# A change to a kernel

A Trainium2 kernel in raw Bass. Each change is traced through the code before it is run; then its result is given, and at the end why.

## The inputs

From the reference program:

~~~python
D_MODEL = 1024
BATCH = 1
SEQ = 512
DEPTH = 2
CHUNK = 64
N_META = 16
N_MIXERS = 2
D_FF = 4 * D_MODEL
EPS = 1e-6
M_HEADS = 8
M_DQK = D_MODEL // (2 * M_HEADS)
M_DV = D_MODEL // M_HEADS
M_QK = M_HEADS * M_DQK
M_V = M_HEADS * M_DV
M_IN = 2 * M_QK + 2 * M_V + 2 * M_HEADS
M_CHUNK = 64
A_HEADS = 8
A_DH = D_MODEL // (2 * A_HEADS)
A_DV = 2 * A_DH
Q_BLOCK = 128
SUBLN_EPS = 1e-5
N_MLSTM = (DEPTH + 1) // 2
N_DIFF = DEPTH // 2
kernel_name = "hybrid_mlstm_diffattn_stream_encoder"
_drawn_inputs = setup_inputs
def setup_inputs(seed: int = 0) -> dict:
    key = jax.random.key(seed)
    ks = jax.random.split(key, 16)
    nrm = jax.random.normal
    f32 = jnp.float32
    x = nrm(ks[0], (BATCH, SEQ, D_MODEL), f32)
    meta_tokens = nrm(ks[1], (N_META, D_MODEL), f32)
    norm_gains = 1.0 + 0.02 * nrm(ks[2], (DEPTH, 2, D_MODEL), f32)
    mlstm_w_in = nrm(ks[3], (N_MLSTM, D_MODEL, M_IN), f32) * D_MODEL ** -0.5
    ig_bias = 0.1 * nrm(ks[4], (N_MLSTM, M_HEADS), f32)
    fg_bias = jnp.linspace(3.0, 6.0, M_HEADS, dtype=f32)[None, :] + 0.1 * nrm(ks[5], (N_MLSTM, M_HEADS), f32)
    mlstm_b_gate = jnp.concatenate([ig_bias, fg_bias], axis=-1)
    mlstm_head_gain = 1.0 + 0.02 * nrm(ks[6], (N_MLSTM, M_V), f32)
    mlstm_w_out = nrm(ks[7], (N_MLSTM, M_V, D_MODEL), f32) * M_V ** -0.5
    diff_w_in = nrm(ks[8], (N_DIFF, D_MODEL, 3 * D_MODEL), f32) * D_MODEL ** -0.5
    diff_lambda = 0.1 * nrm(ks[9], (N_DIFF, 4, A_DH), f32)
    diff_head_gain = 1.0 + 0.02 * nrm(ks[10], (N_DIFF, A_HEADS * A_DV), f32)
    diff_w_out = nrm(ks[11], (N_DIFF, A_HEADS * A_DV, D_MODEL), f32) * (A_HEADS * A_DV) ** -0.5
    mlp_w_up = nrm(ks[12], (DEPTH, D_MODEL, D_FF), f32) * D_MODEL ** -0.5
    mlp_w_down = nrm(ks[13], (DEPTH, D_FF, D_MODEL), f32) * D_FF ** -0.5
    final_gain = 1.0 + 0.02 * nrm(ks[14], (D_MODEL,), f32)
    return {"x": x, "meta_tokens": meta_tokens, "norm_gains": norm_gains,
            "mlstm_w_in": mlstm_w_in, "mlstm_b_gate": mlstm_b_gate,
            "mlstm_head_gain": mlstm_head_gain, "mlstm_w_out": mlstm_w_out,
            "diff_w_in": diff_w_in, "diff_lambda": diff_lambda,
            "diff_head_gain": diff_head_gain, "diff_w_out": diff_w_out,
            "mlp_w_up": mlp_w_up, "mlp_w_down": mlp_w_down, "final_gain": final_gain}
def setup_inputs(seed=0):
    import zlib
    import numpy as np
    out = dict(_drawn_inputs(seed))
    spreads = {}
    factors = {'mlstm_head_gain': 5.08, 'diff_lambda': 8.0, 'diff_head_gain': 7.245, 'final_gain': 2.853}
    for name, (base, spread) in spreads.items():
        noise = np.random.default_rng([zlib.crc32(name.encode()), seed]).standard_normal(out[name].shape)
        drawn = base * np.exp(spread * noise) if base else spread * noise
        out[name] = __import__('jax').numpy.asarray(drawn.astype(out[name].dtype))
    for name, factor in factors.items():
        out[name] = (out[name] * factor).astype(out[name].dtype)
    return out
~~~

## The kernel

This version passes the check below. Parts that the changes do not touch are left out, as marked.

~~~python
from contextlib import ExitStack
import math
import concourse.bass as bass
from concourse import mybir
ALU = mybir.AluOpType
ACT = mybir.ActivationFunctionType
AX = mybir.AxisListType
F32 = mybir.dt.float32
F32R = mybir.dt.float32r
BF16 = mybir.dt.bfloat16
ds = bass.ds
P = 128
D = 1024
NMETA = 16
X = 512
T = NMETA + X
HALF = T // 2
CB = D // P
FF = 4096
GROUPS = FF // D
HEADS = 8
DQK = 64
GATE_COL = 3072
FG_ROW = 32
# ... lines 25 to 37 left out
U_END = 192
ALL = [(0, HALF), (HALF, HALF)]
SEQ = [(NMETA, X)]
B_SUM = 6
# ... lines 42 to 46 left out
          (2, 256, 528, B_S0 + 3, 0), (4, 512, 528, B_S0 + 3, 272)]
DCOL = [sum(q[2] - q[1] for q in PIECES[:n]) for n in range(len(PIECES) + 1)]
DW = DCOL[-1]
D_FULL = DCOL[-2]
# ... lines 51 to 56 stand in the diff
def wait(eng, sem, value):
    if not isinstance(value, int) or value > 0:
        eng.wait_ge(sem, value)
def heads_loop(eng, lead, step, tail=1):
    pairs = (HEADS - 1 - lead) // 2
# ... lines 62 to 70 left out
def program(nc, a, out):
    with ExitStack() as ctx:
        cursor = [(nc.sbuf_base + 63) // 64 * 64]
        limit = nc.sbuf_usable_end
        def place(name, shape, dt, where, end):
            size = 2 if dt == BF16 else 4
            for n in shape[1:]:
                size *= n
            size = (size + 31) // 32 * 32
            assert where[0] + size <= end, (name, where[0] + size - end)
            t = nc.alloc_sbuf_tensor_at(name, shape, dt, offset=where[0])
            where[0] += size
            return t
        def new(name, shape, dt=F32):
            return place(name, shape, dt, cursor, limit)
        h = new("h", [P, CB, T])
        y_at = cursor[0]
        yh = new("yh", [P, CB, T], F32R)
        yl = new("yl", [P, CB, T], F32R)
        y_end = a_at = cursor[0]
        ah = new("ah", [P, CB, T], F32R)
        al = new("al", [P, CB, T], F32R)
# ... lines 93 to 95 left out
        raw = new("raw", [P, RAW, CB, 2 * P])
        tbuf = new("tbuf", [P, T])
        abuf = new("abuf", [P, T])
        acc = new("acc", [P, T])
        rb = new("rb", [P, T])
        ident = new("ident", [P, P])
# ... lines 102 to 109 stand in the diff
        bias_f = new("bias_f", [64, 1])
        stat = new("stat", [P, 2, 8])
        lam = new("lam", [P, 8])
        ucol = new("ucol", [P, 5, HEADS])
        neg_row = new("neg_row", [1, P], BF16)
        one_row = new("one_row", [1, 64], BF16)
        lamv = new("lamv", [P, 4, DQK])
        arena = cursor[0]
        w0 = [arena]
        xin = place("xin", [P, 4, D], F32, w0, limit)
        meta_in = place("meta_in", [NMETA, D], F32, w0, limit)
        w0 = [arena]
        qkf, vf0, nf = (place(n, [P, T], F32, w0, limit) for n in ("qkf", "vf0", "nf"))
        ks, qhs, qls, vth0, of, mbc, nmbc, dmat = (
# ... lines 124 to 127 left out
        w0 = [a_at]
        gx, gabs, gexp, gln, glf, gone = (place(n, [64, T], F32, w0, a_end)
                                          for n in ("gx", "gabs", "gexp", "gln", "glf", "gone"))
        gi, gb, gu, gm, gnm = (place(n, [HEADS, T], F32, w0, a_end) for n in ("gi", "gb", "gu", "gm", "gnm"))
# ... lines 132 to 134 left out
        w0 = [arena]
# ... lines 136 to 139 left out
        khs = [[place(f"khs{par}{c}", [P, T], F32R, w0, limit) for c in range(2)] for par in range(2)]
        kls = [[place(f"kls{par}{c}", [P, T], F32R, w0, limit) for c in range(2)] for par in range(2)]
        vth1 = [place(f"vth1{par}", [P, 5, P], F32, w0, limit) for par in range(2)]
        att = place("att", [P, 4, X], F32, w0, limit)
        att_meta = place("att_meta", [NMETA, X], F32, w0, limit)
        attn = place("attn", [P, 4, T], F32, w0, limit)
# ... lines 146 to 155 stand in the diff
            return ctx.enter_context(nc.semaphore(name))
        def sems(names):
            return [sem(n) for n in names.split()]
# ... lines 159 to 165 stand in the diff
        split_hi, split_lo, unit_done, evac = sems("split_hi split_lo unit_done evac")
        h_ready, yh_done, y_ready, sq_done, acc_done, sum_done, ln_done, rb_ready = sems(
            "h_ready yh_done y_ready sq_done acc_done sum_done ln_done rb_ready")
        relu_done, sqa_done, ah_done, a_ready = sems("relu_done sqa_done ah_done a_ready")
        gate_mm, gate_dve, gate_act, u_t, ucol_rd = sems("gate_mm gate_dve gate_act u_t ucol_rd")
        stack_hi, stack_lo, v_t, vth_rd, dpre, dexp, dready, emn_done = sems(
            "stack_hi stack_lo v_t vth_rd dpre dexp dready emn_done")
        s_done, p_ready, pv_done, den_done, num_rd, den_sq, x_rd, ssq_done, t_rd = sems(
            "s_done p_ready pv_done den_done num_rd den_sq x_rd ssq_done t_rd")
        lsig, w_done, hln_done, e_done, rs_rd, z_mul, zh_rd, z_ready = sems(
            "lsig w_done hln_done e_done rs_rd z_mul zh_rd z_ready")
        x_in = [sem(f"x_in{i}") for i in range(4)]
        unit_in = [sem(f"unit_in{i}") for i in range(3)]
        half_in = sem("half_in")
        qhi_done, qlo_done, khi_done, klo_done, v_t1, vt_rd1, meta_t, meta_rd = sems(
            "qhi_done qlo_done khi_done klo_done v_t1 vt_rd1 meta_t meta_rd")
        pv_done1, pv_rd1, ssq_done1, hln_done1, rs_rd1, z_mul1, zh_rd1 = sems(
            "pv_done1 pv_rd1 ssq_done1 hln_done1 rs_rd1 z_mul1 zh_rd1")
        sc_done = [sem(f"sc_done{c}") for c in range(2)]
        max_done = [sem(f"max_done{c}") for c in range(2)]
# ... lines 186 to 192 stand in the diff
            return w.rearrange("(k p) m -> p k m", p=P)[:, :, ds(c0, n)]
        def halves(t):
            return t.rearrange("p (s n) -> p s n", s=2)
# ... lines 196 to 202 left out
        def _(sp):
# ... lines 204 to 207 left out
            sp.dma_start(graw[:, :, :], columns(w_in0, GATE_COL, 16)).then_inc(small_in, 16)
            bg = a["mlstm_b_gate"].rearrange("l (g o) -> (l g) o", o=1)
            sp.dma_start(bias_i[:, :], bg[0:HEADS, :]).then_inc(small_in, 16)
            sp.dma_start(bias_f[FG_ROW:FG_ROW + HEADS, :], bg[HEADS:2 * HEADS, :]).then_inc(small_in, 16)
            load_x(1)
            def load(slot, src, split=None):
                if split is not None:
                    sp.wait_ge(split_lo, split)
# ... lines 216 to 243 left out
            def mlp(layer, base):
                up = a["mlp_w_up"][layer]
                down = a["mlp_w_down"][layer].rearrange("(g k p) m -> g p k m", k=CB, p=P)
                with sp.Fori(0, GROUPS) as g:
                    for j in range(4):
                        load(j % 2, columns(up, g * D + 256 * j, 256), g * 16 + (base + 2 * j - 2))
                    for j in range(4):
                        src = down[ds(g, 1), :, :, 256 * j:256 * j + 256].rearrange("g p k m -> p (g k) m")
# ... lines 252 to 257 left out
            with sp.Fori(0, HEADS) as i:
                for j in range(3):
                    load_unit(j, columns(w_in1, i * P + D * j, P), i * 3 + (U_IN1 + j - 2))
# ... lines 261 to 267 stand in the diff
        def _(pool):
            nc.gpsimd.memset(ones[:, :], 1.0).then_inc(ones_made, 1)
            pool.wait_ge(ones_made, 1)
            nc.gpsimd.affine_select(out=ident[:, :], in_=ones[:, :], compare_op=ALU.is_equal, fill=0.0, base=0,
# ... lines 272 to 274 left out
            nc.gpsimd.memset(eps_d[:, :], EPS).then_inc(consts, 1)
# ... lines 276 to 282 left out
            for c in range(1, CB):
                pool.wait_ge(sq_done, c + 1)
                wait(pool, acc_done, c if c > 1 else 0)
                nc.gpsimd.tensor_tensor(acc[:, :], abuf[:, :] if c == 1 else acc[:, :], (abuf, tbuf)[c % 2][:, :],
                                        ALU.add).then_inc(acc_done, 2 if c == 1 else 1)
# ... lines 288 to 303 stand in the diff
                pool.wait_ge(dexp, n1 + 1)
                for c0, w in DIAG:
                    blk = dmat[1 - par][0:w, c0:c0 + w]
# ... lines 307 to 314 stand in the diff
                return nc.scalar.activation(o, i, ACT.Copy, scale=scale)
            def split(u, k, layer):
                if isinstance(u, int) and u >= U_END:
# ... lines 318 to 321 left out
                wait(act, unit_done, u - RING + 1)
                copy(wh[:, k, :, :], raw[:, k // 2, :, P * (k % 2):P * (k % 2) + P]).then_inc(split_hi, 1)
            def split_unit(u, j, layer, head):
                act.wait_ge(unit_in[j], head * 16 + (CAME[layer][j] + 1) * 16)
                if layer == 0 and j == 0:
                    act.wait_ge(half_in, head * 16 + 16)
                wait(act, unit_done, u - 2)
                copy(wh[:, j, :, :], raw[:, j // 2, :, P * (j % 2):P * (j % 2) + P]).then_inc(split_hi, 1)
            def norm_prep(n, b, spans):
                t0 = spans[0][0]
                copy(yh[:, b, t0:T], h[:, b, t0:T], gains[:, 8 * n + b:8 * n + b + 1]).then_inc(yh_done, 1)
                wait(act, acc_done, 8 * n + b if n > 0 else b - 1)
                sq = tbuf if n == 0 and b % 2 else abuf
                nc.scalar.activation(sq[:, t0:T], h[:, b, t0:T], ACT.Square).then_inc(sq_done, 1)
            def norm_factor(n, spans, bank=B_SUM):
                act.wait_ge(sum_done, n + 1)
                src = ps[:, bank:bank + 2, 0:HALF] if len(spans) == 2 else ps[:, bank, 0:X]
                nc.scalar.activation(tokens(rb[:, :], spans), src, ACT.Ln, bias=eps_d[:, 0:1], scale=1.0 / D).then_inc(ln_done, 1)
                act.wait_ge(ln_done, n + 1)
                nc.scalar.activation(tokens(rb[:, :], spans), tokens(rb[:, :], spans), ACT.Exp, scale=-0.5).then_inc(rb_ready, 1)
            nc.scalar.preload_act_table_set("natural_log_exp_and_others")
# ... lines 343 to 348 stand in the diff
            act.wait_ge(hm_rd, 1)
            act.wait_ge(gain_rd, 1)
            for c in range(CB):
                act.wait_ge(hx_rd, c + 1)
# ... lines 353 to 362 stand in the diff
            act.wait_ge(gate_act, 2)
            nc.scalar.activation(gln[fg, :], gexp[fg, :], ACT.Ln, bias=1.0).then_inc(gate_act, 1)
            def decays(n1, par):
                act.wait_ge(dpre, n1 + 1)
# ... lines 367 to 375 stand in the diff
                    nc.scalar.activation(tbuf[:, :], of[par][:, :], ACT.Abs).then_inc(lsig, 1)
                    act.wait_ge(lsig, hd * 3 + 1)
                    nc.scalar.activation(tbuf[:, :], tbuf[:, :], ACT.Exp, scale=-1.0).then_inc(lsig, 1)
                    act.wait_ge(lsig, hd * 3 + 2)
                    nc.scalar.activation(tbuf[:, :], tbuf[:, :], ACT.Ln, bias=1.0).then_inc(lsig, 1)
                if nxt:
# ... lines 382 to 385 left out
                    wait(act, s_done, hd)
                    copy(ks[1 - par][0:64, :], qkf[64:128, :])
                    copy(qhs[1 - par][0:64, :], qkf[0:64, :])
                    copy(qhs[1 - par][64:128, :], qkf[0:64, :]).then_inc(stack_hi, 1)
# ... lines 390 to 394 left out
                if exists(hd):
                    act.wait_ge(pv_done, hd + 1)
                    wait(act, z_ready, hd)
                    wait(act, ssq_done, hd)
                    for b, t0, t1 in ((B_ND, 0, QSPLIT), (B_ND + 1, QSPLIT, T)):
                        copy(nf[:, t0:t1], ps[:, b, 0:t1 - t0], gains[:, ds(hd + 32, 1)])
# ... lines 401 to 408 stand in the diff
                    nc.scalar.activation(acc[:, 0:QSPLIT], ps[:, B_ND, 0:QSPLIT], ACT.Square)
                    nc.scalar.activation(acc[:, QSPLIT:T], ps[:, B_ND + 1, 0:T - QSPLIT], ACT.Square).then_inc(den_sq, 1)
                    act.wait_ge(t_rd, hd + 1)
# ... lines 412 to 427 stand in the diff
            heads_loop(act, 1, step0, tail=0)
            def out_product(layer, base, n, spans):
                for k in range(8):
                    if k < 6:
                        split(base + k + 4, k % 4, layer)
                    act.wait_ge(h_ready, base_h(n) + k + 1)
                    norm_prep(n, k, spans)
            def base_h(n):
                return 8 * (n - 1)
            def up_units(layer, base, g_all, spans, factor=None):
                t0 = spans[0][0]
                for k in range(8):
# ... lines 440 to 443 left out
                    nc.scalar.activation(abuf[:, t0:T], tbuf[:, t0:T], ACT.Square).then_inc(sqa_done, 1)
                    nc.scalar.activation(ah[:, k, t0:T], tbuf[:, t0:T], ACT.Square).then_inc(ah_done, 1)
            def mlp(layer, base, spans):
# ... lines 447 to 456 left out
                for k in range(8):
                    if layer == 0 and k >= 8 - AHEAD:
                        split_unit(U_IN1 + k + AHEAD - 8, k + AHEAD - 8, 1, 0)
                    else:
                        split(last + 8 + k + AHEAD, (k + AHEAD) % 4, layer)
# ... lines 462 to 467 stand in the diff
            mlp(0, U_MLP0, ALL)
            split_unit(U_IN1 + 2, 2, 1, 0)
            norm_factor(2, ALL)
            def scores(n, i, c):
                act.wait_ge(max_done[c], n + 1)
                if c == 0:
                    wait(act, attn_rd, n - 1)
                w = NMETA + P * (i + 1)
                b = B_SC[c]
                src = ps[:, b, 0:w] if i < 3 else ps[:, b:b + 2, 0:HALF]
                e = es[c][i % 2]
                dst = e[:, 0:w] if i < 3 else halves(e[:, :])
                nc.scalar.activation(dst, src, ACT.Exp, bias=stat[:, i % 2, c:c + 1],
                                     accum_out=stat[:, i % 2, 2 + c:3 + c]).then_inc(exp_done[c], 1)
            def turned(hd, n, i):
                act.wait_ge(at_t, n + 1)
                if i == 0:
                    wait(act, pv_done1, hd)
# ... lines 486 to 491 left out
            def step1(hd, par, pair):
# ... lines 493 to 544 left out
                if exists(hd - 1):
                    act.wait_ge(ssq_done1, hd)
                    nc.scalar.activation(acc[:, NMETA:T], ps[:, B_PV1, :], ACT.Ln, bias=eps_s[:, 0:1]).then_inc(hln_done1, 1)
                    act.wait_ge(hln_done1, hd)
                    nc.scalar.activation(acc[:, NMETA:T], acc[:, NMETA:T], ACT.Exp, scale=-0.5).then_inc(rs_rd1, 1)
                if exists(n1):
                    split_unit(n1 * 3 + (U_IN1 + 4), 1, 1, n1 + 1)
                if exists(hd - 1):
                    act.wait_ge(z_mul1, hd)
                    copy(ah[:, ds(hd - 1, 1), NMETA:T].rearrange("p o t -> p (o t)"), zf[:, :]).then_inc(zh_rd1, 1)
# ... lines 555 to 568 stand in the diff
            def split(u, k):
                if isinstance(u, int) and u >= U_END:
                    return
                dve.wait_ge(split_hi, u + 1)
                V.tensor_tensor(wl[:, k, :, :], raw[:, k // 2, :, P * (k % 2):P * (k % 2) + P],
                                wh[:, k, :, :].bitcast(F32), ALU.subtract).then_inc(split_lo, 1)
            def norm_prep(n, b, spans):
                t0 = spans[0][0]
                dve.wait_ge(yh_done, 8 * n + b + 1)
                V.scalar_tensor_tensor(yl[:, b, t0:T], h[:, b, t0:T], gains[:, 8 * n + b:8 * n + b + 1],
                                       yh[:, b, t0:T].bitcast(F32), ALU.mult, ALU.subtract).then_inc(y_ready, 1)
                dve.wait_ge(sq_done, 8 * n + b + 1)
                if b == 0:
                    V.tensor_copy(acc[:, t0:T], abuf[:, t0:T]).then_inc(acc_done, 1)
                else:
                    dve.wait_ge(acc_done, 8 * n + b)
                    V.tensor_tensor(acc[:, t0:T], acc[:, t0:T], abuf[:, t0:T], ALU.add).then_inc(acc_done, 1)
            def scaled(u, k, spans, dest, src=None):
# ... lines 587 to 593 stand in the diff
            x_out(0)
            x_out(1)
            dve.wait_ge(small_in, 3 * 16)
            dve.wait_ge(gw_zero, 2)
            V.tensor_copy(gwh[:, :, 0:HEADS], graw[:, :, 0:HEADS])
            V.tensor_copy(gwh[:, :, FG_ROW:FG_ROW + HEADS], graw[:, :, HEADS:2 * HEADS]).then_inc(gwh_done, 1)
            dve.wait_ge(gwh_done, 1)
            V.tensor_tensor(gwl[:, :, 0:HEADS], graw[:, :, 0:HEADS], gwh[:, :, 0:HEADS].bitcast(F32), ALU.subtract)
            V.tensor_tensor(gwl[:, :, FG_ROW:FG_ROW + HEADS], graw[:, :, HEADS:2 * HEADS],
                            gwh[:, :, FG_ROW:FG_ROW + HEADS].bitcast(F32), ALU.subtract).then_inc(gw_ready, 1)
            for c in range(CB):
                dve.wait_ge(yh_done, c + 1)
                V.scalar_tensor_tensor(yl[:, c, :], h[:, c, :], gains[:, c:c + 1], yh[:, c, :].bitcast(F32),
                                       ALU.mult, ALU.subtract).then_inc(y_ready, 1)
                if c in (1, 3):
                    split(c // 2, c // 2)
                if c + 2 < CB:
                    x_out(c + 2)
            ig, fg = slice(0, HEADS), slice(FG_ROW, FG_ROW + HEADS)
# ... lines 613 to 624 stand in the diff
            dve.wait_ge(consts, 8)
            V.tensor_tensor_scan(gb[:, :], gone[ig, :], glf[ig, :], 0.0, ALU.mult, ALU.add).then_inc(gate_dve, 1)
            dve.wait_ge(gate_dve, 6)
            V.tensor_tensor(gu[:, :], gi[:, :], gb[:, :], ALU.subtract).then_inc(gate_dve, 1)
            dve.wait_ge(gate_dve, 7)
            V.tensor_tensor_scan(gm[:, :], gu[:, :], gu[:, :], 0.0, ALU.max, ALU.max).then_inc(gate_dve, 1)
            dve.wait_ge(gate_dve, 8)
            V.tensor_tensor(gnm[:, :], gb[:, :], gm[:, :], ALU.add).then_inc(gate_dve, 1)
            dve.wait_ge(gate_dve, 9)
            V.tensor_scalar(gnm[:, :], gnm[:, :], -1.0, NM_MAX, ALU.mult, ALU.min).then_inc(gate_dve, 1)
            def blk(t, j):
                return t[:, ds(j, 1), :].rearrange("p o t -> p (o t)")
            def exponents(n1, par, pair):
                wait(dve, den_done, n1 - 1)
                dve.wait_ge(mrow_in[1 - par], pair * 16 + 16 * (par + 1))
# ... lines 640 to 644 left out
            def step0(hd, par, pair):
                n1, nxt = hd + 1, exists(hd + 1)
                first = isinstance(hd, int) and hd < 0
# ... lines 648 to 701 left out
            def residual(u, k, b, spans, ready=None, src=None):
                dve.wait_ge(unit_done, u + 1)
                ins = V.tensor_tensor(tokens(h[:, b, :], spans), src or banks(k, spans), tokens(h[:, b, :], spans), ALU.add)
                ins.then_inc(evac, 1)
                if ready is not None:
                    dve.wait_ge(evac, u + 1)
                    V.nop().then_inc(h_ready, 1)
# ... lines 709 to 714 left out
            def up_units(base, spans, g_all, factor=None):
                t0 = spans[0][0]
                for k in range(8):
# ... lines 718 to 721 left out
                    V.scalar_tensor_tensor(tokens(tbuf[:, :], spans), banks(k, spans), 0.0, tokens(rb[:, :], spans),
                                           ALU.max, ALU.mult).then_inc(evac, 1)
# ... lines 724 to 726 left out
                    V.tensor_tensor(al[:, k, t0:T], abuf[:, t0:T], ah[:, k, t0:T].bitcast(F32), ALU.subtract).then_inc(a_ready, 1)
# ... lines 728 to 731 left out
            def mlp(layer, base, spans):
# ... lines 733 to 735 left out
                with dve.Fori(1, GROUPS - 1) as g:
                    up_units(g * 16 + base, spans, g + g0)
                    down_units(g * 16 + (base + 8), spans)
                last = base + 16 * (GROUPS - 1)
# ... lines 740 to 748 stand in the diff
            V.tensor_tensor(lamv[:, 2, :], lamv[:, 2, :], lamv[:, 3, :], ALU.mult).then_inc(lam_dve, 1)
            dve.wait_ge(lam_dve, 1)
            V.tensor_reduce(lam[:, 0:2], lamv[:, :, :].rearrange("p (a b) d -> p a b d", b=2)[:, :, 0, :], AX.X, ALU.add).then_inc(lam_dve, 1)
            dve.wait_ge(lam_act, 1)
            V.scalar_tensor_tensor(lam[:, 4:5], lam[:, 3:4], -LAMBDA_INIT, lam[:, 2:3], ALU.add, ALU.subtract).then_inc(lam_dve, 1)
            V.tensor_scalar(gains[:, 40:48], gains[:, 40:48], 1.0 - LAMBDA_INIT, None, ALU.mult).then_inc(lam_dve, 1)
# ... lines 755 to 790 left out
            def step1(hd, par, pair):
# ... lines 792 to 826 left out
                if exists(hd - 1):
                    dve.wait_ge(rs_rd1, hd)
                    V.tensor_tensor(zf[:, :], zf[:, :], acc[:, NMETA:T], ALU.mult).then_inc(z_mul1, 1)
                if exists(n1):
                    wait(dve, v_t1, n1)
# ... lines 832 to 834 left out
                if exists(hd - 1):
                    dve.wait_ge(zh_rd1, hd)
                    V.tensor_tensor(blk(al, hd - 1)[:, NMETA:T], zf[:, :], blk(ah, hd - 1)[:, NMETA:T].bitcast(F32),
                                    ALU.subtract).then_inc(z_ready, 1)
# ... lines 839 to 850 stand in the diff
            def blocks(u, slot, mh, ml, spans, bank, free, kb0=0, kb1=CB, block_wait=None):
                if kb0 == 0:
                    pe.wait_ge(split_lo, u + 1)
                    wait(pe, evac, free)
                for kb in range(kb0, kb1):
                    if block_wait is not None:
                        block_wait(kb)
                    for n, (w, m) in enumerate(((wh, mh), (wh, ml), (wl, mh))):
                        for s, (t0, w_) in enumerate(spans):
                            last = mm(ps[:, bank + s, 0:w_], w[:, slot, kb, :], m[:, kb, t0:t0 + w_],
                                      start=(kb == 0 and n == 0), stop=(kb == CB - 1 and n == 2))
                if kb1 == CB:
                    last.then_inc(unit_done, 1)
            def unit(u, k, mh, ml, spans, block_wait=None):
                if len(spans) == 2:
                    blocks(u, k % 4, mh, ml, spans, 2 * (k % 2), u - 1, block_wait=block_wait)
                else:
                    blocks(u, k % 4, mh, ml, spans, k % 4, u - 3, block_wait=block_wait)
            def mean_squares(n, spans, bank=B_SUM):
                pe.wait_ge(acc_done, 8 * n + 8)
                for s, (t0, w) in enumerate(spans):
                    last = mm(ps[:, bank + s, 0:w], ones[:, :], acc[:, t0:t0 + w], start=True, stop=True)
                last.then_inc(sum_done, 1)
# ... lines 874 to 877 left out
            def part0(n1, j, kb0, kb1):
                first = isinstance(n1, int) and n1 == 0
                if first and j == 2:
                    pe.wait_ge(ln_done, 1)
                blocks(n1 * 3 + j, j, yh, yl, ALL, 2 * j if first else 0, 0 if first else n1 * 3 + j, kb0, kb1)
# ... lines 883 to 896 left out
            def step0(hd, par, pair):
                n1, nxt = hd + 1, exists(hd + 1)
                first = isinstance(hd, int) and hd < 0
                if exists(hd):
                    pe.wait_ge(stack_lo, hd + 1)
                    wait(pe, p_ready, hd)
                    if isinstance(hd, int) and hd == 0:
                        pe.wait_ge(evac, 3)
                    for j, t0, t1, b, c in PIECES:
                        s0, rows = TILES0[j]
                        for m, q in enumerate((qhs[par], qls[par])):
                            last = mm(ps[0:rows, b, c:c + t1 - t0], ks[par][:, s0:s0 + rows], q[:, t0:t1],
                                      start=(m == 0), stop=(m == 1))
                    last.then_inc(s_done, 1)
                if nxt and not first:
# ... lines 912 to 922 stand in the diff
                    out_part0(1, 0, 3)
# ... lines 924 to 930 stand in the diff
                if exists(hd):
                    pe.wait_ge(den_sq, hd + 1)
# ... lines 933 to 939 stand in the diff
                    pe.wait_ge(rb_ready, 1)
                    for s, (t0, w) in enumerate(TILES0):
                        last = nc.tensor.transpose(ps[0:w, B_SUM, 8 * s:8 * s + 8], gu[:, t0:t0 + w],
                                                   ident[0:HEADS, 0:HEADS])
                    last.then_inc(u_t, 1)
                    pe.wait_ge(ucol_rd, 1)
                if nxt:
                    pe.wait_ge(evac, n1 * 3 + 2)
                    wait(pe, t_rd, n1)
# ... lines 949 to 952 left out
            def turn_x(c):
                pe.wait_ge(x_in[c // 2], 16)
                wait(pe, hx_rd, c - 1)
                for i in range(4):
# ... lines 957 to 964 stand in the diff
                                           ident[0:NMETA, 0:NMETA])
            last.then_inc(meta_t0, 1)
            turn_x(0)
            turn_x(1)
            pe.wait_ge(gw_ready, 1)
            pe.wait_ge(gain_rd, 1)
            pe.wait_ge(hm_rd, 1)
            for kb in range(CB):
                if kb + 2 < CB:
                    turn_x(kb + 2)
                pe.wait_ge(y_ready, kb + 1)
                for n, (w, m) in enumerate(((gwh, yh), (gwh, yl), (gwl, yh))):
                    for s, (t0, w_) in enumerate(ALL):
                        last = mm(ps[0:40, 6 + s, 0:w_], w[:, kb, :], m[:, kb, t0:t0 + w_],
# ... lines 979 to 990 stand in the diff
                out_part0(k, 6, 7)
            out_part0(2, 0, 7)
            for k in range(3):
                out_part0(k, 7, CB)
            pe.wait_ge(t_rd, HEADS)
            for k in range(3, 8):
                blocks(U_OUT0 + k, k % 4, ah, al, ALL, 2 * (k % 4), U_OUT0 + k - 3)
            def mlp(layer, base, spans):
                g0 = 4 * layer
                def group(u0, g, first=False):
                    for k in range(8):
                        unit(u0 + k, k, yh, yl, spans, y_block(2 * layer + 1) if first and k == 0 else None)
                        if first and k == 0:
                            mean_squares(2 * layer + 1, spans)
                    for k in range(8):
# ... lines 1006 to 1012 stand in the diff
                free = n1 * 3 + (U_IN1 + (-2, 0, 2)[j])
                first = isinstance(n1, int) and n1 == 0
                if first:
                    free = U_IN1
                blocks(n1 * 3 + (U_IN1 + j), j, yh, yl, SEQ if j == 0 else ALL,
                       B_Q1 if j == 0 else 4 if first and j == 2 else 0, free, kb0, kb1, block_wait)
            def scores(n, i, par):
                w = NMETA + P * (i + 1)
                cuts = [(0, w)] if i < 3 else ALL
                for c in range(2):
                    wait(pe, exp_done[c], n)
# ... lines 1024 to 1058 left out
            def step1(hd, par, pair):
                n1, nxt = hd + 1, exists(hd + 1)
# ... lines 1061 to 1137 left out
            for k in range(2):
                out_part(k, 6, 7)
            for k in range(4):
                out_part(k, 7 if k < 2 else 6, CB)
# ... lines 1142 to 1153 stand in the diff
def kernel(**inputs):
    import numpy as _np
    import concourse.bacc as _bacc
# ... lines 1157 to 1169 left out
~~~

## The check

Each version is built for the chip and then run in the instruction-level simulator with its race detector on. The run must end, and the outputs must be finite and agree with the reference within bounds. A version can fail by a data race, a semaphore race, a deadlock, NaN or inf, wrong values, a read of memory that it has not written, or a refusal by the build. The simulator fills memory that was never written with NaN and refuses most reads of bytes that still belong to an earlier tile.

## Change 1, to the kernel above

~~~diff
--- before.py
+++ after.py
@@ -51,6 +51,8 @@
 P_BANKS = [(B_S0, 384, 0), (B_S0 + 1, 416, 384), (B_S0 + 2, 272, 800), (B_S0 + 3, 272, 1072)]
 DIAG = [(DCOL[0], 128), (DCOL[1], 128), (DCOL[5], 128), (DCOL[3], 128), (DCOL[6], 16)]
 B_SC, B_TR1, B_PV1 = (2, 4), 6, 7
+LAST_BANKS = [0, 1, 2, 3, 0, 1, 0, 1]
+OUT_BANKS = [(4, 5), (6, 7), (2, 3), (1, 0)]
 B_Q1 = 3
 TILES0 = [(0, 128), (128, 128), (256, 128), (384, 128), (512, 16)]
 TILES1 = [(16, 128), (144, 128), (272, 128), (400, 128), (0, 16)]
@@ -102,8 +104,8 @@
         ones = new("ones", [P, P])
         causal = new("causal", [P, P])
         head_mean = new("head_mean", [P, P])
-        gains = new("gains", [P, 48])
-        gain_rows = new("gain_rows", [48, P])
+        gains = new("gains", [P, 56])
+        gain_rows = new("gain_rows", [56, P])
         eps_d = new("eps_d", [P, 1])
         eps_s = new("eps_s", [P, 1])
         bias_i = new("bias_i", [HEADS, 1])
@@ -146,10 +148,8 @@
         es = [[place("e00", [P, T], F32, w0, limit), place("e01", [P, T], F32, w0, limit)],
               [tbuf, place("e11", [P, T], F32, w0, limit)]]
         zf = place("zf", [P, X], F32, w0, limit)
-        w0 = [arena]
-        fin = place("fin", [P, 4, D], F32, w0, limit)
-        gfin = place("gfin", [P, D], F32, w0, limit)
-        sqf = place("sqf", [P, D], F32, w0, limit)
+        hg = place("hg", [P, CB, X], F32, [y_at], y_end)
+        fin = place("fin", [P, 4, D], F32, [arena], limit)
         ps = ctx.enter_context(nc.psum_tensor("ps", [P, 8, 512], F32))
         gate_rows = nc.dram_tensor("gate_rows", [2 * HEADS, T], F32).ap()
         def sem(name):
@@ -159,7 +159,7 @@
         raw_in = [sem(f"raw_in{i}") for i in range(RAW)]
         mrow_in = [sem(f"mrow_in{i}") for i in range(2)]
         nrow_in = [sem(f"nrow_in{i}") for i in range(2)]
-        small_in, gains_in, meta_come, lamv_in, gfin_in, gate_sent, out_sent = sems("small_in gains_in meta_come lamv_in gfin_in gate_sent out_sent")
+        small_in, gains_in, meta_come, lamv_in, m_sent, nm_sent, out_sent = sems("small_in gains_in meta_come lamv_in m_sent nm_sent out_sent")
         ones_made, consts, ident_made, gain_t, gain_rd, gw_zero, gwh_done, gw_ready = sems(
             "ones_made consts ident_made gain_t gain_rd gw_zero gwh_done gw_ready")
         x_t, hx_rd, meta_t0, hm_rd = sems("x_t hx_rd meta_t0 hm_rd")
@@ -186,7 +186,8 @@
         exp_done = [sem(f"exp_done{c}") for c in range(2)]
         rden_rd, nlam_rd, e1_rd, attn_rd, at_t, at_rd = sems("rden_rd nlam_rd e1_rd attn_rd at_t at_rd")
         lam_dve, lam_act = sems("lam_dve lam_act")
-        out_t, fsq, fln, frs, fmul = sems("out_t fsq fln frs fmul")
+        hg_done, fsum, fln, frs, fmul_act, fmul_dve = sems("hg_done fsum fln frs fmul_act fmul_dve")
+        out_t = [sem(f"out_t{i}") for i in range(2)]
         w_in0, w_in1 = a["mlstm_w_in"][0], a["diff_w_in"][0]
         w_out0, w_out1 = a["mlstm_w_out"][0], a["diff_w_out"][0]
         def columns(w, c0, n):
@@ -261,7 +262,8 @@
             out_weights(w_out1, U_OUT1)
             mlp(1, U_MLP1)
             for i in range(4):
-                sp.wait_ge(fmul, i + 1)
+                sp.wait_ge(fmul_act, i + 1)
+                sp.wait_ge(fmul_dve, i + 1)
                 sp.dma_start(out[0, P * i:P * (i + 1), :], fin[:, i, :]).then_inc(out_sent, 16)
             sp.wait_ge(out_sent, 4 * 16)
         @block.gpsimd
@@ -288,16 +290,19 @@
             nc.gpsimd.memset(gone[:, :], 1.0).then_inc(consts, 1)
             pool.dma_start(lamv[:, :, :], a["diff_lambda"][0:1].broadcast_to([P, 4, DQK])).then_inc(lamv_in, 16)
             pool.wait_ge(consts, 8)
+            pool.wait_ge(gate_dve, 8)
+            pool.dma_start(gate_rows[0:HEADS, :], gm[:, :]).then_inc(m_sent, 16)
             pool.wait_ge(gate_dve, 10)
-            pool.dma_start(gate_rows[0:HEADS, :], gm[:, :]).then_inc(gate_sent, 16)
-            pool.dma_start(gate_rows[HEADS:2 * HEADS, :], gnm[:, :]).then_inc(gate_sent, 16)
-            pool.wait_ge(gate_sent, 32)
+            pool.dma_start(gate_rows[HEADS:2 * HEADS, :], gnm[:, :]).then_inc(nm_sent, 16)
+            pool.wait_ge(m_sent, 16)
             def step0(hd, par, pair):
                 n1 = hd + 1
                 if not exists(n1):
                     return
                 wait(pool, dpre, hd)
                 pool.dma_start(mbc[1 - par][:, :], gate_rows[ds(n1, 1), :].broadcast_to([P, T])).then_inc(mrow_in[1 - par], 16)
+                if isinstance(hd, int) and hd < 0:
+                    pool.wait_ge(nm_sent, 16)
                 wait(pool, x_rd, hd)
                 pool.dma_start(nmbc[1 - par][:, :],
                                gate_rows[ds(n1 + HEADS, 1), :].broadcast_to([P, T])).then_inc(nrow_in[1 - par], 16)
@@ -307,8 +312,6 @@
                     last = nc.gpsimd.tensor_tensor(blk, blk, causal[0:w, 0:w], ALU.mult)
                 last.then_inc(dready, 1)
             heads_loop(pool, 1, step0, tail=0)
-            pool.wait_ge(z_ready, 2 * HEADS)
-            pool.dma_start(gfin[:, :], a["final_gain"].rearrange("(o d) -> o d", o=1).broadcast_to([P, D])).then_inc(gfin_in, 16)
         @block.scalar
         def _(act):
             def copy(o, i, scale=1.0):
@@ -343,6 +346,7 @@
             act.dma_start(gain_rows[0:32, :], a["norm_gains"].rearrange("l n (c p) -> (l n c) p", p=P)).then_inc(gains_in, 16)
             act.dma_start(gain_rows[32:40, :], a["mlstm_head_gain"].rearrange("l (c p) -> (l c) p", p=P)).then_inc(gains_in, 16)
             act.dma_start(gain_rows[40:48, :], a["diff_head_gain"].rearrange("l (c p) -> (l c) p", p=P)).then_inc(gains_in, 16)
+            act.dma_start(gain_rows[48:56, :], a["final_gain"].rearrange("(c p) -> c p", p=P)).then_inc(gains_in, 16)
             act.dma_start(meta_in[:, :], a["meta_tokens"]).then_inc(meta_come, 16)
             act.wait_ge(meta_t0, 1)
             copy(h[:, :, 0:NMETA], ps[:, 7, 0:P].rearrange("p (c t) -> p c t", t=NMETA)).then_inc(hm_rd, 1)
@@ -353,10 +357,10 @@
                 norm_prep(0, c, ALL)
                 if c in (0, 2):
                     split_unit(c // 2, c // 2, 0, 0)
+            split_unit(2, 2, 0, 0)
             norm_factor(0, ALL, 4)
-            split_unit(2, 2, 0, 0)
             fg = slice(FG_ROW, FG_ROW + HEADS)
-            act.wait_ge(gate_dve, 4)
+            act.wait_ge(gate_dve, 2)
             nc.scalar.activation(gabs[fg, :], gx[fg, :], ACT.Abs).then_inc(gate_act, 1)
             act.wait_ge(gate_act, 1)
             nc.scalar.activation(gexp[fg, :], gabs[fg, :], ACT.Exp, scale=-1.0).then_inc(gate_act, 1)
@@ -367,9 +371,16 @@
                 d = dmat[1 - par]
                 nc.scalar.activation(d[:, 0:D_FULL], d[:, 0:D_FULL], ACT.Exp, scale=-1.0)
                 nc.scalar.activation(d[0:16, D_FULL:DW], d[0:16, D_FULL:DW], ACT.Exp, scale=-1.0).then_inc(dexp, 1)
+            def row(par, pair):
+                act.wait_ge(nrow_in[1 - par], pair * 16 + 16 * (par + 1))
+                nc.scalar.activation(nmbc[1 - par][:, :], nmbc[1 - par][:, :], ACT.Exp, scale=2.0).then_inc(emn_done, 1)
             def step0(hd, par, pair):
                 n1, nxt = hd + 1, exists(hd + 1)
                 first = isinstance(hd, int) and hd < 0
+                if first:
+                    act.wait_ge(u_t, 1)
+                    copy(ucol[:, 0:4, :], ps[:, B_SUM, 0:32].rearrange("p (s g) -> p s g", s=4))
+                    copy(ucol[0:16, 4, :], ps[0:16, B_SUM, 32:40]).then_inc(ucol_rd, 1)
                 if exists(hd):
                     act.wait_ge(evac, hd * 3 + 3)
                     wait(act, w_done, hd)
@@ -401,8 +412,8 @@
                         last = nc.scalar.activation(abuf[:, t0:t1], ps[:, b, 0:t1 - t0], ACT.Square)
                     last.then_inc(num_rd, 1)
                 if nxt:
-                    act.wait_ge(nrow_in[1 - par], pair * 16 + 16 * (par + 1))
-                    nc.scalar.activation(nmbc[1 - par][:, :], nmbc[1 - par][:, :], ACT.Exp, scale=2.0).then_inc(emn_done, 1)
+                    if not first:
+                        row(par, pair)
                     split_unit(n1 * 3 + 4, 1, 0, n1 + 1)
                 if exists(hd):
                     act.wait_ge(den_done, hd + 1)
@@ -412,16 +423,14 @@
                     nc.scalar.activation(acc[:, :], acc[:, :], ACT.Ln).then_inc(hln_done, 1)
                     act.wait_ge(e_done, hd + 1)
                     nc.scalar.activation(acc[:, :], acc[:, :], ACT.Exp).then_inc(rs_rd, 1)
-                if first:
-                    act.wait_ge(u_t, 1)
-                    copy(ucol[:, 0:4, :], ps[:, B_SUM, 0:32].rearrange("p (s g) -> p s g", s=4))
-                    copy(ucol[0:16, 4, :], ps[0:16, B_SUM, 32:40]).then_inc(ucol_rd, 1)
-                    decays(0, 1)
                 if nxt:
                     act.wait_ge(v_t, n1 + 1)
                     wait(act, pv_done, hd)
                     copy(vth0[1 - par][:, 0:4, :], ps[:, B_ND, :].rearrange("p (s e) -> p s e", e=P))
                     copy(vth0[1 - par][0:16, 4, :], ps[0:16, B_ND + 1, 0:P]).then_inc(vth_rd, 1)
+                if first:
+                    decays(0, 1)
+                    row(1, -1)
                 if exists(hd):
                     act.wait_ge(z_mul, hd + 1)
                     copy(ah[:, ds(hd, 1), :].rearrange("p o t -> p (o t)"), nf[:, :]).then_inc(zh_rd, 1)
@@ -462,6 +471,11 @@
                     if layer == 0:
                         act.wait_ge(h_ready, base_h(2) + k + 1)
                         norm_prep(2, k, ALL)
+                    else:
+                        act.wait_ge(h_ready, base_h(4) + k + 1)
+                        wait(act, acc_done, 32 + k)
+                        nc.scalar.activation(abuf[:, NMETA:T], h[:, k, NMETA:T], ACT.Square).then_inc(sq_done, 1)
+                        copy(hg[:, k, :], h[:, k, NMETA:T], gains[:, 48 + k:49 + k]).then_inc(hg_done, 1)
             out_product(0, U_OUT0, 1, ALL)
             act.wait_ge(lam_dve, 2)
             nc.scalar.activation(lam[:, 2:4], lam[:, 0:2], ACT.Exp).then_inc(lam_act, 1)
@@ -555,14 +569,14 @@
             heads_loop(act, 1, step1)
             out_product(1, U_OUT1, 3, SEQ)
             mlp(1, U_MLP1, SEQ)
+            act.wait_ge(fsum, 1)
+            nc.scalar.activation(lam[:, 0:4], ps[:, 0, 0:4], ACT.Ln, bias=eps_d[:, 0:1], scale=1.0 / D).then_inc(fln, 1)
+            act.wait_ge(fln, 1)
+            nc.scalar.activation(lam[:, 0:4], lam[:, 0:4], ACT.Exp, scale=-0.5).then_inc(frs, 1)
+            act.wait_ge(frs, 1)
             for i in range(4):
-                act.wait_ge(out_t, i + 1)
-                nc.scalar.activation(sqf[:, :].rearrange("p (b n) -> p b n", b=2), ps[:, 2 * i:2 * i + 2, :], ACT.Square,
-                                     accum_out=lam[:, i:i + 1]).then_inc(fsq, 1)
-                act.wait_ge(fsq, i + 1)
-                nc.scalar.activation(lam[:, i:i + 1], lam[:, i:i + 1], ACT.Ln, bias=eps_d[:, 0:1], scale=1.0 / D).then_inc(fln, 1)
-                act.wait_ge(fln, i + 1)
-                nc.scalar.activation(lam[:, i:i + 1], lam[:, i:i + 1], ACT.Exp, scale=-0.5).then_inc(frs, 1)
+                act.wait_ge(out_t[0], i + 1)
+                copy(fin[:, i, 0:X], ps[:, OUT_BANKS[i][0], :], lam[:, i:i + 1]).then_inc(fmul_act, 1)
         @block.vector
         def _(dve):
             V = nc.vector
@@ -587,7 +601,7 @@
                 dve.wait_ge(unit_done, u + 1)
                 V.tensor_tensor(tokens(dest, spans), src or banks(k, spans), tokens(rb[:, :], spans), ALU.mult).then_inc(evac, 1)
             dve.wait_ge(gain_t, 1)
-            V.tensor_copy(gains[:, :], ps[:, 6, 0:48]).then_inc(gain_rd, 1)
+            V.tensor_copy(gains[:, :], ps[:, 6, 0:56]).then_inc(gain_rd, 1)
             def x_out(c):
                 dve.wait_ge(x_t, c + 1)
                 V.tensor_copy(h[:, c, NMETA:T], ps[:, 4 + c % 2, :]).then_inc(hx_rd, 1)
@@ -613,12 +627,12 @@
             split(2, 2)
             dve.wait_ge(rb_ready, 1)
             dve.wait_ge(gate_mm, 1)
-            V.tensor_tensor(halves(gi[:, :]), ps[ig, 6:8, 0:HALF], halves(rb[ig, :]), ALU.mult).then_inc(gate_dve, 1)
             V.tensor_tensor(halves(gx[fg, :]), ps[fg, 6:8, 0:HALF], halves(rb[fg, :]), ALU.mult).then_inc(gate_dve, 1)
             dve.wait_ge(gate_dve, 1)
+            V.tensor_scalar(gx[fg, :], gx[fg, :], bias_f[fg, 0:1], None, ALU.add).then_inc(gate_dve, 1)
+            V.tensor_tensor(halves(gi[:, :]), ps[ig, 6:8, 0:HALF], halves(rb[ig, :]), ALU.mult).then_inc(gate_dve, 1)
+            dve.wait_ge(gate_dve, 3)
             V.tensor_scalar(gi[:, :], gi[:, :], bias_i[:, 0:1], None, ALU.add).then_inc(gate_dve, 1)
-            dve.wait_ge(gate_dve, 2)
-            V.tensor_scalar(gx[fg, :], gx[fg, :], bias_f[fg, 0:1], None, ALU.add).then_inc(gate_dve, 1)
             dve.wait_ge(gate_act, 3)
             V.scalar_tensor_tensor(glf[ig, :], gx[fg, :], 0.0, gln[fg, :], ALU.min, ALU.subtract).then_inc(gate_dve, 1)
             dve.wait_ge(gate_dve, 5)
@@ -740,9 +754,17 @@
                 up_units(last, spans, g0 + GROUPS - 1)
                 for k in range(8):
                     split(last + 8 + k + AHEAD, (k + AHEAD) % 4)
-                    residual(last + 8 + k, k, k, spans, ready=layer)
+                    residual(last + 8 + k, k, k, spans, ready=layer,
+                             src=ps[:, LAST_BANKS[k], :] if layer == 1 else None)
                     if layer == 0:
                         norm_prep(2, k, ALL)
+                    else:
+                        dve.wait_ge(sq_done, 32 + k + 1)
+                        if k == 0:
+                            V.tensor_copy(acc[:, NMETA:T], abuf[:, NMETA:T]).then_inc(acc_done, 1)
+                        else:
+                            dve.wait_ge(acc_done, 32 + k)
+                            V.tensor_tensor(acc[:, NMETA:T], acc[:, NMETA:T], abuf[:, NMETA:T], ALU.add).then_inc(acc_done, 1)
             out_product(U_OUT0, 1, ALL)
             dve.wait_ge(lamv_in, 16)
             V.tensor_tensor(lamv[:, 0, :], lamv[:, 0, :], lamv[:, 1, :], ALU.mult)
@@ -839,12 +861,10 @@
             heads_loop(dve, 1, step1)
             out_product(U_OUT1, 3, SEQ)
             mlp(1, U_MLP1, SEQ)
-            dve.wait_ge(gfin_in, 16)
+            dve.wait_ge(frs, 1)
             for i in range(4):
-                dve.wait_ge(frs, i + 1)
-                V.scalar_tensor_tensor(fin[:, i, :].rearrange("p (b n) -> p b n", b=2), ps[:, 2 * i:2 * i + 2, :],
-                                       lam[:, i:i + 1], gfin[:, :].rearrange("p (b n) -> p b n", b=2),
-                                       ALU.mult, ALU.mult).then_inc(fmul, 1)
+                dve.wait_ge(out_t[1], i + 1)
+                V.tensor_scalar(fin[:, i, X:D], ps[:, OUT_BANKS[i][1], :], lam[:, i:i + 1], None, ALU.mult).then_inc(fmul_dve, 1)
         @block.tensor
         def _(pe):
             mm = nc.tensor.matmul
@@ -912,11 +932,16 @@
                     part0(n1, 0, 0, CB)
                 elif not nxt:
                     out_part0(0, 0, 4)
+                late = isinstance(hd, int) and hd == 0
+                if late:
+                    part0(n1, 1, 0, CB)
                 if exists(hd):
                     pe.wait_ge(p_ready, hd + 1)
                     pe.wait_ge(vth_rd, hd + 1)
                     weighted(par, vth0[par], pv_done)
-                if nxt and not first:
+                if late:
+                    part0(n1, 2, 0, 4)
+                elif nxt and not first:
                     part0(n1, 1, 0, CB)
                 elif not nxt:
                     out_part0(0, 4, 6)
@@ -924,7 +949,9 @@
                 if exists(hd):
                     pe.wait_ge(num_rd, hd + 1)
                     weighted(par, None, den_done)
-                if nxt:
+                if late:
+                    part0(n1, 2, 4, CB)
+                elif nxt:
                     part0(n1, 2, 0, 4)
                 else:
                     out_part0(1, 3, 6)
@@ -933,7 +960,7 @@
                     mm(ps[:, B_ND, 0:QSPLIT], head_mean[:, :], abuf[:, 0:QSPLIT], start=True, stop=True)
                     mm(ps[:, B_ND + 1, 0:T - QSPLIT], head_mean[:, :], abuf[:, QSPLIT:T],
                        start=True, stop=True).then_inc(ssq_done, 1)
-                if nxt:
+                if nxt and not late:
                     part0(n1, 2, 4, CB)
                 if first:
                     pe.wait_ge(gate_dve, 7)
@@ -957,8 +984,8 @@
                     last = nc.tensor.transpose(ps[:, 4 + c % 2, P * i:P * (i + 1)], xin[:, i, P * c:P * (c + 1)], ident[:, :])
                 last.then_inc(x_t, 1)
             pe.wait_ge(ident_made, 1)
-            pe.wait_ge(gains_in, 3 * 16)
-            nc.tensor.transpose(ps[:, 6, 0:48], gain_rows[:, :], ident[0:48, 0:48]).then_inc(gain_t, 1)
+            pe.wait_ge(gains_in, 4 * 16)
+            nc.tensor.transpose(ps[:, 6, 0:56], gain_rows[:, :], ident[0:56, 0:56]).then_inc(gain_t, 1)
             pe.wait_ge(meta_come, 16)
             for c in range(CB):
                 last = nc.tensor.transpose(ps[:, 7, NMETA * c:NMETA * (c + 1)], meta_in[:, P * c:P * (c + 1)],
@@ -979,12 +1006,12 @@
                                   start=(kb == 0 and n == 0), stop=(kb == CB - 1 and n == 2))
                 if kb == CB - 1:
                     last.then_inc(gate_mm, 1)
+                    mean_squares(0, ALL, 4)
                 if kb >= 1:
                     part0(0, 0, kb - 1, kb)
                 if kb >= 4:
                     part0(0, 1, kb - 4, kb - 3)
             part0(0, 0, 7, CB)
-            mean_squares(0, ALL, 4)
             part0(0, 1, 4, CB)
             heads_loop(pe, 1, step0, tail=0)
             for k in range(2):
@@ -1006,7 +1033,7 @@
                         unit(u0 + (8 + k), k, ah, al, spans,
                              (lambda kb: pe.wait_ge(a_ready, g * 8 + (kb + 1))) if k == 0 else None)
                 group(base, g0, True)
-                with pe.Fori(1, GROUPS) as g:
+                with pe.Fori(1, GROUPS - layer) as g:
                     group(g * 16 + base, g + g0)
             mlp(0, U_MLP0, ALL)
             def part(n1, j, kb0, kb1, block_wait=None):
@@ -1142,12 +1169,35 @@
             for k in range(4, 8):
                 unit(U_OUT1 + k, k, ah, al, SEQ)
             mlp(1, U_MLP1, SEQ)
+            def turn_out(c, tiles):
+                pe.wait_ge(hg_done, c + 1)
+                for i in tiles:
+                    last = nc.tensor.transpose(ps[:, OUT_BANKS[i][c // 4], P * (c % 4):P * (c % 4 + 1)],
+                                               hg[:, c, P * i:P * (i + 1)], ident[:, :])
+                    if c % 4 == 3:
+                        last.then_inc(out_t[c // 4], 1)
+            for k in range(8):
+                unit(U_END - 16 + k, k, yh, yl, SEQ)
+            for k in range(8):
+                u = U_END - 8 + k
+                blocks(u, k % 4, ah, al, SEQ, LAST_BANKS[k], u - 3 if k < 6 else u - 1, block_wait=
+                       (lambda kb: pe.wait_ge(a_ready, 56 + kb + 1)) if k == 0 else None)
+                if k >= 2:
+                    turn_out(k - 2, (0, 1))
+            turn_out(6, (0, 1))
+            for c in range(7):
+                turn_out(c, (2,))
             pe.wait_ge(evac, U_END)
+            for c in range(4):
+                turn_out(c, (3,))
+            pe.wait_ge(acc_done, 40)
             for i in range(4):
-                for c in range(CB):
-                    last = nc.tensor.transpose(ps[:, 2 * i + c // 4, P * (c % 4):P * (c % 4 + 1)],
-                                               h[:, c, NMETA + P * i:NMETA + P * (i + 1)], ident[:, :])
-                last.then_inc(out_t, 1)
+                last = mm(ps[:, 0, i:i + 1], acc[:, NMETA + P * i:NMETA + P * (i + 1)], ones[:, 0:1], start=True, stop=True)
+            last.then_inc(fsum, 1)
+            turn_out(7, (0, 1, 2))
+            pe.wait_ge(fln, 1)
+            for c in range(4, 8):
+                turn_out(c, (3,))
 _INS = ["x", "meta_tokens", "norm_gains", "mlstm_w_in", "mlstm_b_gate", "mlstm_head_gain", "mlstm_w_out",
         "diff_w_in", "diff_lambda", "diff_head_gain", "diff_w_out", "mlp_w_up", "mlp_w_down", "final_gain"]
 _OUTS = [((1, X, D), "float32")]
~~~

### Trace

1. Hunks in order.
- Constants: `LAST_BANKS`, `OUT_BANKS`.
- `gains`/`gain_rows` grow 48 to 56.
- `hg` at `y_at`; `gfin`, `sqf` go.
- Semaphores `m_sent`, `nm_sent`, `hg_done`, `fsum`, `fmul_act`, `fmul_dve`, `out_t[2]`.
- SP waits on both `fmul` semaphores.
- Pool: `gm` sent at `gate_dve` 8, `gnm` at 10; the `gfin` load goes.
- ACT: fourth gain DMA; `split_unit(2, 2, 0, 0)` before `norm_factor`; gate wait 2; `ucol` copies first in step -1; `row` after `decays`; `hg` and squares in the last MLP; new tail.
- DVE: 56 columns; gate reorder; `acc` sums in the last MLP; half of the final multiply.
- PE: `late` order in step 0; 56-row transpose; `mean_squares(0, ALL, 4)` earlier; `GROUPS - layer`; unrolled last group with `turn_out`.

2. Gains. Four DMAs fill rows 0:32, 32:40, 40:48 and 48:56; PE waits `4 * 16`. The transpose is 56 rows with `ident[0:56, 0:56]` into bank 6, and DVE copies 56 columns. `gain_rd` is waited on by ACT before its first gain read. Every byte has a writer.

3. Gate counter on DVE: gx 1, gx bias 2, gi 3, gi bias 4, glf 5, gb 6, gu 7, gm 8, gnm 9 and 10. ACT's `gate_dve` 2 means the biased gx; the Trainium skill's PSUM page states that the VectorE queue is strict FIFO, and all increments come from DVE. The wait for 3 stands between the write of gi and its bias, the wait for 1 between those of gx. Pool's 8 covers gm, and later DVE instructions only read gm.

4. Could row DMAs read `gate_rows` too early? `m_sent` 16 precedes any `mbc` load. In step -1 Pool waits `nm_sent` 16 before the first `nmbc` load. Each DMA has its own semaphore, so no partial count mixes. Overlay: gm and gnm lie in the ah/al space; the first `ah` write in step 0 follows `z_mul`. `m_sent` comes before `mrow_in`, and `nm_sent` before `nrow_in[0]`, on which ACT's `row` waits. Both source reads end earlier.

5. Early `mean_squares`, banks 4 and 5. Does DVE still read x there? It waits `acc_done` 8, which Pool reaches (2, then six single increments) after `sq_done` 8; ACT squares block 7 after `hx_rd` 8. The banks are free. Pool's sum needs nothing from PE past `turn_x(7)`. `part0(0, 2)` in bank 4 still waits `ln_done` 1. The unit 2 split needs its own load and `unit_done` 0, so moving it cannot make ACT wait for PE.

6. ACT step -1. `u_t` needs PE's unit 2, whose split is already issued, `gate_dve` 7, fed by ACT's `gate_act` 3 issued earlier, and `rb_ready`. It needs no evacuation, since the first units wait for 0. PE then waits `ucol_rd`, the next ACT work. `row(1, -1)` waits `nrow_in[0]` at -16+32 = 16, the first load. `v_t` now precedes `decays(0, 1)`: PE needs `evac` 2 and `ucol_rd`. The printed start of `exponents` waits only for `mrow_in` at n1 = 0; the DVE body is left out.

7. PE step 0, `late`, n1 = 1. Order: unit 3, unit 4, weighted pv, unit 5 blocks 0-3, weighted den, unit 5 rest. Each unit appears once with blocks 0..7. Units 4 and 5 need `evac` 4 and 5, in bank 0. Splits: ACT issues unit 4 in step -1 after `unit_done` 2. Unit 5's issue is not printed; by its slot it needs `unit_done` 3, met in step -1. Does DVE evacuate units 3 and 4 before waiting on `pv_done` 1 or `den_done` 1? Those lines are left out. The printed `wait(dve, den_done, n1 - 1)` is 0 at n1 = 1, so it does not close a cycle. Nothing printed shows one.

8. Last group numbers. U_END is 192, so `last` is 176 and the downs are 184..191. `Fori(1, 3)` covers the groups at +16 and +32; the unrolled one is +48. The a_ready wait is 56+kb+1, equal to g = 7. Banks:
- 184..187 in 0..3, previously 180..183, `evac` u-3 = 181 for bank 0;
- 188 in bank 0 after 184: waits 185;
- 189 in bank 1: waits 186;
- 190 in bank 0 after 188: waits 189;
- 191 in bank 1 after 189: waits 190.
DVE reads `ps[:, LAST_BANKS[k], :]`, the same banks.

9. `hg` is 8*512*4 = 16384 bytes per partition, inside yh's 16896. ACT writes it after `h_ready` 24+k+1, which needs unit 184 done; the last yh readers, 176..183, precede on PE, whose matmuls complete in order. `abuf` at k = 0: its last reader is DVE's al subtract, counted in a_ready 64, which unit 184 waited for. Later k wait `acc_done` 32+k. DVE waits `sq_done` 33+k, then adds. Norms 0..3 give 32, so the end is 40.

10. Does a cycle arise between PE and ACT? After unit 184+k, PE waits `hg_done` k-1 for block k-2. That needs `evac` of unit 184+k-2 and the squares chain on ACT and DVE. In that loop ACT's split at k waits unit 184+k, already issued before the turn that needs `hg_done` k-1; it depends on no later PE work. DVE's matching split follows. Units 188..191 are split in trips 0..3, ahead of need.

11. Output banks. Tiles 0 and 1 use 4, 5, 6, 7, disjoint from the units in 0..3; the bank 6 sum was read by `norm_factor(3, ...)` before rb was used. Tile 2 in banks 2, 3 starts after `hg_done` 7, past the evacuation of 187. Tile 3 follows `evac` 192, in bank 1. The four sum columns go to bank 0, each start/stop alone; a start clears bits, not data. `acc` as stationary with `ones[:, 0:1]` gives per-token sums over the partitions. PE waits `fln` 1 before bank 0 is reused, so ACT's read has ended. Turning block 7 touches 5, 7, 3 while ACT may read 0, 4, 6, 2 or 1: no shared bank.

12. Counts: `out_t[0]` rises for tiles 0, 1 at c = 3, then 2, then 3; `out_t[1]` for 0, 1, 2 and 3 at c = 7. ACT and DVE wait i+1 in that order. lam 0:4 leaves the lambda in column 4 alone, and `frs` 1 guards both readers. Gain is in `hg`; the sum uses ungained h. The halves 0:512 and 512:1024 match c//4. SP waits for both. The `fin` writes come after all attention readers through the output and MLP chain.

13. The riskiest new access is bank 0, from unit 190 to the sum to tile 3; `evac` 192 and `fln` 1 close it. The remaining doubt is the DVE order in step 0, not printed, where a late evacuation would hang PE. On the printed lines, the forecast is that the version passes.

Verdict before the run: it passes the check (chance of passing: 83 in 100).

### Result

The version passed the check.

## Why change 1 passed

A near version failed with a data race:

~~~text
PsumBankConflict: PSUM bank conflict (core 0): DVE READ(ps) and the earlier PE WRITE(ps) both use PSUM bank 5, partitions 0-31, and nothing orders them: the earlier instruction is PE instruction #8131 and engine DVE is only synchronized with PE instructions through #8130.
Prior Instruction I-9352 :  PE Matmult wait:S[hg_done]>=8 out=[dt.float32@ps_set+2944:[[4096, 128], [1, 128]]] in=[dt.float32@ident_61_set:[[128, 128], [1, 128]], dt.float32@hg_136_set+3584:[[4096, 128], [1, 128]]] start_tensor_calc=True stop_tensor_calc=True is_transpose=True tile_size=(128, 128) tile_position=(0, 0)  update:S[out_t]++1
[cut]
~~~

From that version to this one:

~~~diff
--- before.py
+++ after.py
@@ -187,5 +187,6 @@
         rden_rd, nlam_rd, e1_rd, attn_rd, at_t, at_rd = sems("rden_rd nlam_rd e1_rd attn_rd at_t at_rd")
         lam_dve, lam_act = sems("lam_dve lam_act")
-        hg_done, out_t, fsum, fln, frs, fmul_act, fmul_dve = sems("hg_done out_t fsum fln frs fmul_act fmul_dve")
+        hg_done, fsum, fln, frs, fmul_act, fmul_dve = sems("hg_done fsum fln frs fmul_act fmul_dve")
+        out_t = [sem(f"out_t{i}") for i in range(2)]
         w_in0, w_in1 = a["mlstm_w_in"][0], a["diff_w_in"][0]
         w_out0, w_out1 = a["mlstm_w_out"][0], a["diff_w_out"][0]
@@ -575,5 +576,5 @@
             act.wait_ge(frs, 1)
             for i in range(4):
-                act.wait_ge(out_t, 2 * i + 1)
+                act.wait_ge(out_t[0], i + 1)
                 copy(fin[:, i, 0:X], ps[:, OUT_BANKS[i][0], :], lam[:, i:i + 1]).then_inc(fmul_act, 1)
         @block.vector
@@ -863,5 +864,5 @@
             dve.wait_ge(frs, 1)
             for i in range(4):
-                dve.wait_ge(out_t, 2 * i + 2)
+                dve.wait_ge(out_t[1], i + 1)
                 V.tensor_scalar(fin[:, i, X:D], ps[:, OUT_BANKS[i][1], :], lam[:, i:i + 1], None, ALU.mult).then_inc(fmul_dve, 1)
         @block.tensor
@@ -1175,5 +1176,5 @@
                                                hg[:, c, P * i:P * (i + 1)], ident[:, :])
                     if c % 4 == 3:
-                        last.then_inc(out_t, 1)
+                        last.then_inc(out_t[c // 4], 1)
             for k in range(8):
                 unit(U_END - 16 + k, k, yh, yl, SEQ)
~~~

The easiest place to break is the handover of finished output halves. PE finishes them out of tile order: first halves of tiles 0, 1, 2, 3 (`c` = 3), then second halves of 0, 1, 2 by `turn_out(7, (0, 1, 2))`, then tile 3's. `last.then_inc(out_t[c // 4], 1)` counts each kind alone, so `dve.wait_ge(out_t[1], i + 1)` can be met only by second halves, in order.

The near version had one `out_t`, and DVE waited `2 * i + 2`. The values were first halves 1 to 4, then second halves 5, 6, 7, 8. DVE needed 5, 6, 7 for tiles 0, 1, 2 but waited for 2, 4, 6; only the last wait, 8, was right. ACT needed 1, 2, 3, 4 and waited for 1, 3, 5, 7: the first wait was exact, the others late but safe.

The message fits tile 0: offset 2944 = 5*512 + 384 is bank 5, and `hg` offset 3584 = 7*512 is block 7. PE is known only through #8130, likely the last `fsum` matmul reached through `frs`; #8131 is the first block 7 transpose. The deciding rule, from message and code, is that a wait must be one that can be met only once the awaited write is done. The Trainium skill's PSUM page also makes such a bank overlap an error on the chip (not run).

The trace in hindsight. The forecast was right. Step 12 decided it, with the `out_t` order; step 11 supplied the banks. False statements stand in step 10, one of them "Units 188..191 are split in trips 0..3". `AHEAD` is left out, but `split_unit(U_IN1 + k + AHEAD - 8, ...)` followed by `split_unit(U_IN1 + 2, 2, 1, 0)` implies 2, so the trips are 2..5. For the same reason "ACT's split at k waits unit 184+k" is false: the split in trip k is of unit 186+k, and with the four slots (`RING` is left out, 4 is inferred from `% 4`) `u - RING + 1` asks only for units through 182+k. The conclusion holds: unit 191, split in trip 5, needs nothing from PE later than itself. Step 7 rested on left-out lines for DVE's evacuations and unit 5's split; step 6 for DVE's body. The pass settles those doubts in the simulator.

To carry over. When a change makes one engine finish pieces in a new order for two consumers, list the semaphore's value after each increment and check that each wait can be met only once its own piece is written.
